# A change to a kernel

A Trainium2 kernel in raw Bass. Each change is traced through the code before it is run; then its result is given, and at the end why.

## The inputs

From the reference program:

~~~python
D_MODEL = 1024
BATCH = 1
SEQ = 256
DEPTH = 1
N_MEM = 256
GRID_W = 64
EPS = 1e-6
ATT_HEADS = 8
ATT_KV_HEADS = 2
ATT_HEAD_DIM = 64
ATT_Q_DIM = ATT_HEADS * ATT_HEAD_DIM
ATT_KV_DIM = ATT_KV_HEADS * ATT_HEAD_DIM
ATT_BLOCK = 128
ROPE_THETA = 10000.0
ROPE_PAIRS_PER_AXIS = ATT_HEAD_DIM // 4
HG_HEADS = 4
HG_HEAD_K = 128
HG_HEAD_V = 128
HG_KEY_DIM = HG_HEADS * HG_HEAD_K
HG_VAL_DIM = HG_HEADS * HG_HEAD_V
HG_CHUNK = 32
MIX_WIDTH = ATT_Q_DIM + HG_VAL_DIM
IN_SPLITS = (ATT_Q_DIM, ATT_KV_DIM, ATT_KV_DIM, HG_KEY_DIM, HG_KEY_DIM, HG_KEY_DIM, HG_VAL_DIM, HG_VAL_DIM)
N_IN = ATT_Q_DIM + 2 * ATT_KV_DIM + 3 * HG_KEY_DIM + 2 * HG_VAL_DIM
X_HEADS = 4
X_HEAD_DIM = D_MODEL // X_HEADS
D_FF = 2816
CONV_W = 3
CHUNK = 64
Q_BLOCK = 128
RMS_EPS = 1e-6
MAX_STREAM_OFFSET_CHUNKS = 512
DA_HEADS = 8
DA_HEAD_DIM = 64
DA_QK_WIDTH = DA_HEADS * 2 * DA_HEAD_DIM
DA_V_DIM = 2 * DA_HEAD_DIM
DA_V_WIDTH = DA_HEADS * DA_V_DIM
MLA_HEADS = 8
MLA_Q_RANK = 384
MLA_KV_RANK = 256
def setup_inputs(seed=0):
    out = dict(first_inputs(seed))
    for name, value in second_inputs(seed + 1).items():
        if name != "x":
            out[name + "_2"] = value
    return out
def setup_inputs(seed=0):
    import zlib
    import numpy as np
    out = dict(_drawn_inputs(seed))
    spreads = {}
    factors = {'q_norm_g': 8.0,
     'k_norm_g': 6.89,
     'conv_b': 3.45,
     'lambda_q1_2': 64.0,
     'lambda_k1_2': 5.265,
     'lambda_q2_2': 36.04,
     'lambda_k2_2': 27.048,
     'da_subln_2': 13.831,
     'q_a_norm_2': 8.0,
     'kv_a_norm_2': 4.694,
     'ln_ffn_post_2': 2.782}
    for name, (base, spread) in spreads.items():
        noise = np.random.default_rng([zlib.crc32(name.encode()), seed]).standard_normal(out[name].shape)
        drawn = base * np.exp(spread * noise) if base else spread * noise
        out[name] = jnp.asarray(drawn.astype(out[name].dtype))
    for name, factor in factors.items():
        out[name] = (out[name] * factor).astype(out[name].dtype)
    return out
~~~

## The kernel

This version passes the check below. Parts that the changes do not touch are left out, as marked.

~~~python
from contextlib import ExitStack
import numpy as np
import concourse.bass as bass
from concourse import mybir
F32 = mybir.dt.float32
F32R = mybir.dt.float32r
BF16 = mybir.dt.bfloat16
I32 = mybir.dt.int32
ALU = mybir.AluOpType
ACT = mybir.ActivationFunctionType
AX = mybir.AxisListType
P = 128
S = 256
D = 1024
KT = D // P
R = S // P
EPS = 1e-6
ATT_HEADS, ATT_KV, ATT_DIM = 8, 2, 64
HG_HEADS, HG_DIM = 4, 128
X_HEADS, X_DIM = 4, 256
FF = 2816
FF_TILES = FF // P
FF_STEP = 256
# ... lines 24 to 74 left out
    for level in range(LEVELS - 1):
# ... lines 76 to 78 left out
class Banks:
# ... lines 80 to 84 left out
    def take(self, pe, key, bank, readers=1):
        if self.releases[bank]:
            pe.wait_ge(self.emptied[bank], self.releases[bank])
        self.uses[bank] += 1
        self.releases[bank] += readers
        self.at[key] = (bank, self.uses[bank], self.releases[bank])
    def full(self, key):
        bank, use, _ = self.at[key]
        return self.filled[bank], use
    def empty_but_last(self, key):
        bank, _, done = self.at[key]
        return self.emptied[bank], done - 1
    def empty(self, key):
        bank, _, done = self.at[key]
        return self.emptied[bank], done
    def fill(self, key):
        return self.filled[self.at[key][0]]
    def release(self, key):
        return self.emptied[self.at[key][0]]
def build(nc, a, out):
    ctx = ExitStack()
    with ctx:
        def sb(name, shape, dt=F32):
            return ctx.enter_context(nc.sbuf_tensor("sb_" + name, shape, dt))
# ... lines 109 to 115 left out
        B, B_AT = [], []
# ... lines 117 to 125 left out
        TA, TB = ([sb(n + part, [P, KT * S], F32R) for part in ("hi", "lo")] for n in ("ta", "tb"))
        cst = sb("cst", [P, C_END])
        masks = sb("masks", [P, LEVELS - 1, P])
        ident_col = sb("col", [P, P + COL_END])
# ... lines 130 to 136 stand in the diff
        neghalf = sb("neghalf", [P, 32])
        posi = sb("posi", [P, R], I32)
        ident = ident_col[:, 0:P]
# ... lines 140 to 148 left out
        def pair(T, at=0, k=KT, n=S):
            return tuple(v3(part, at, k, n) for part in T)
        x = v3(XR, 0, R, D)
        rows = v3(B[0], 0, R, D)
        hT1, memT, mixT, hTx, oxT, hTf1 = pair(TA), pair(TB), pair(TA), pair(TB), pair(TA), pair(TB)
        QKV = 768
        qkv = v3(B[1], 0, R, QKV)
# ... lines 156 to 158 left out
        NS = HG_HEADS * S
# ... lines 160 to 164 left out
        rtmp = B[0]
        rec, recsq = v3(B[0], 0, R, 512), v3(B[0], R * 512, R, 512)
        mem = v3(B[8], 0, R, D)
# ... lines 168 to 197 left out
        tcq, tsq, tck, tsk = (sb(n, [P, R, ATT_DIM]) for n in ("tcq", "tsq", "tck", "tsk"))
        lamv = SG[:, 256:512].rearrange("p (v d) -> p v d", v=4)
        bank = [ctx.enter_context(nc.psum_tensor(f"ps{i}", [P, 512], F32)) for i in range(8)]
        G, M = [0, 1, 2, 3], [4, 5, 6, 7]
        banks = Banks([sem(f"filled{i}") for i in range(8)], [sem(f"emptied{i}") for i in range(8)])
        stats = {}
# ... lines 204 to 241 left out
        def gain_at(name):
            return COL_GAIN + KT * GAINS.index(name)
        named = {}
        def s(name):
            if name not in named:
                named[name] = sem(name)
            return named[name]
# ... lines 249 to 323 left out
        for name, loads, _, _ in chunks:
# ... lines 325 to 331 left out
        pieces, pieces_of = [], {}
        def piece(name, src, k0=0):
# ... lines 334 to 375 left out
        first = settle_in_turn(("w_xo0", "w_xo1"), TURN1_PLACES, 0)
        e = settle_ffn(1, TURN1_PLACES, first)
        settle(("qa0", "qa1"), [e[i] for i in (8, 4, 5, 1, 2, 0, 3, 6)])
        first = settle_in_turn(("w_proj_b_20", "w_proj_b_21", "w_o_20", "w_o_21"), TURN2_PLACES, 0)
# ... lines 380 to 398 left out
        reached = {}
        block = ctx.enter_context(nc.Block())
        @block.tensor
        def _(pe):
# ... lines 403 to 436 left out
            def gemm_rows(name, T, part=None, into=None):
                _, _, k, n = chunks[index[name]]
                count = len(pieces_of[name])
                lo, end = {None: (0, count), 0: (0, count // 2), 1: (count // 2, count)}.get(part, part)
                keys = [f"{name}.{r}" for r in range(R)]
# ... lines 442 to 482 left out
            def xo_piece(k, r, held):
# ... lines 484 to 486 left out
                keys = [f"w_xo{c}.{r}" for c in range(2)]
# ... lines 488 to 503 left out
            def turn_rows(name, src, r, half, b, ready, readers):
# ... lines 505 to 510 left out
                mm.then_inc(banks.fill(key), 1)
# ... lines 512 to 519 left out
            def cols_half(name, T, half, js=(0, 1)):
                key = f"{name}.{half}"
                for j in js:
# ... lines 523 to 529 left out
                    if j == 1:
                        mm.then_inc(banks.fill(key), 1)
                    piece_used(m, mm, key if j == 1 else None)
            def turn(key, src, tiles, b, readers):
                banks.take(pe, key, b, readers)
                for j, k in enumerate(tiles):
                    for r in range(R):
# ... lines 537 to 564 stand in the diff
                base = T[:, head * S + r * P:head * S + (r + 1) * P]
                dims = [[2 * h, P // (2 * h)], [NS + h, 2]] + ([[1, h]] if h > 1 else [])
                return bass.AP(base.tensor, base.offset, [list(base.ap[0])] + dims)
            def level(n):
# ... lines 569 to 613 left out
            turned_tiles("mem_norm_g")
# ... lines 615 to 640 left out
            def attend(name, units, ready, scores, values, spans, fill):
                for step in range(units + 2):
                    if step < units:
                        if step == 0:
                            ready()
                        key = f"{name}.s{step}"
                        banks.take(pe, key, M[step % 2], R)
                        scores(step, bank[M[step % 2]]).then_inc(banks.fill(key), 1)
                    run(*fill.get((step, "scored"), ()))
                    if 1 <= step <= units:
                        u = step - 1
                        pe.wait_ge(s(f"{name}_probs"), u + 1)
                        key = f"{name}.t{u}"
                        banks.take(pe, key, M[2])
                        for kt in range(2):
                            for r in range(R):
                                if kt * P < spans[r]:
                                    mm = pe.transpose(
                                        bank[M[2]][:, kt * S + r * P:kt * S + (r + 1) * P],
                                        probs[:, u % 4, r * S + kt * P:r * S + (kt + 1) * P], ident)
                        mm.then_inc(banks.fill(key), 1)
                    run(*fill.get((step, "turned"), ()))
                    if step >= 2:
                        u = step - 2
                        pe.wait_ge(*banks.empty(f"{name}.t{u}"))
                        key = f"{name}.o{u}"
                        banks.take(pe, key, M[3])
                        mm = values(u, bank[M[3]], probsT[:, u % 2, :])
                        mm.then_inc(banks.fill(key), 1)
                    run(*fill.get((step, "valued"), ()))
                    reached[f"{name}.{step}"] = piece_at[0]
            def values_T(v, u_cols, u, o, pT, spans, part=0):
                n = len(u_cols)
                w = u_cols[0][1]
                for j, (c, w) in enumerate(u_cols):
                    for kt in range(2):
                        q0 = 0 if kt * P < spans[0] else P
# ... lines 678 to 683 left out
            def scores1(p):
                keys = [f"att1.s{2 * p + i}" for i in range(2)]
# ... lines 686 to 705 left out
            def values1(p):
# ... lines 707 to 717 left out
                mm.then_inc(banks.fill(key), 1)
# ... lines 719 to 741 left out
            for p in range(ATT_HEADS // 2):
                operand(p, f"att1.o{p}")
# ... lines 744 to 750 stand in the diff
            def readyx():
                for c in range(2):
# ... lines 753 to 773 left out
            def ffn(f, T, second_pass, norm):
                second_pass({6: lambda: turn_norm_rows(norm, 0, 0, M[0]), 7: lambda: turn_norm_rows(norm, 0, 1, M[1])})
                first = (f"f{f}.in0", f"f{f}.in1")
# ... lines 777 to 1054 left out
        def _(sp):
            def load(name):
                for before in raw_before[name]:
                    sp.wait_ge(*lo_done(pieces_of[before][-1]))
                _, loads, _, n = chunks[index[name]]
# ... lines 1060 to 1068 stand in the diff
                if before is not None:
                    sp.wait_ge(s(before), 4)
# ... lines 1071 to 1077 stand in the diff
                    if n in gain_before:
                        row_gain(*gain_before[n])
# ... lines 1080 to 1083 left out
            sp.dma_start(mem, a["mem"].rearrange("(r p) n -> p r n", p=P)).then_inc(s("mem_in"), 16)
# ... lines 1085 to 1093 left out
        def _(pool):
            done = [0]
            def step(ins):
                done[0] += 1
                ins.then_inc(s("pool_step"), 1)
                pool.wait_ge(s("pool_step"), done[0])
            def rstd(name, waits, ms, dim, r_out):
                for w in waits:
                    pool.wait_ge(*w)
                step(pool.tensor_scalar(ms, ms, 1.0 / dim, EPS, ALU.mult, ALU.add))
                pool.tensor_tensor(r_out, ms, neghalf[:, 0:ms.shape[1]], ALU.pow).then_inc(s(f"{name}_rstd"), 1)
            def rstd_of(name):
                rstd(name, [(s(f"{name}_sq"), R)], stats[name][0], DIM[name], stats[name][1])
            def rstd_post(name):
                pool.wait_ge(s(f"{name}_sq"), 4)
                m = stats[name][0]
# ... lines 1110 to 1128 stand in the diff
                    if n > 0:
                        pool.wait_ge(*total_done(d, n))
                    two = totals(d, n).rearrange("p (n two) -> p n two", two=2)
# ... lines 1132 to 1137 stand in the diff
            for r in range(R):
                rstd_rows("w_xo", r)
# ... lines 1140 to 1148 left out
            for n, name in enumerate(ROPE2_ORDER):
# ... lines 1150 to 1155 left out
                dst, units = rope2_out(name)
# ... lines 1157 to 1160 left out
                pool.tensor_tensor(o[:, :, 0], o[:, :, 0], t[:, :, 1], ALU.add).then_inc(s("rope2"), 1)
                pool.tensor_tensor(o[:, :, 1], o[:, :, 1], t[:, :, 0], ALU.add).then_inc(s("rope2"), 1)
# ... lines 1163 to 1180 left out
        def _(act):
# ... lines 1182 to 1189 left out
            def ahead(upto):
                while hi_at[0] < min(upto, len(pieces)):
# ... lines 1192 to 1199 stand in the diff
                        act.wait_ge(*used_at[piece_before[m]])
                    if (name, home[m]) in lent_after:
                        act.wait_ge(*lent_after[name, home[m]])
                    act.activation(piece_pair(m)[0], src, ACT.Copy).then_inc(s("hi_done"), 1)
            def ahead_of(name, n):
                ahead(pieces_of[name][0] + n)
            def pre_norm(name, src, waits, T, gain, between, added=None, before=None):
                if added:
                    before()
                for r in range(R):
                    if not added:
                        for w in waits[r]:
                            act.wait_ge(*w)
                        act.activation(rows[:, r, :], src[:, r, :], ACT.Square,
                                       accum_out=stats[name][0][:, r:r + 1]).then_inc(s(f"{name}_sq"), 1)
                    else:
                        for c in range(2):
                            act.wait_ge(s(added), 2 * r + c + 1)
                            q = slice(c * 512, (c + 1) * 512)
                            act.activation(rows[:, r, q], src[:, r, q], ACT.Square,
                                           accum_out=stats[name][0][:, 2 * c + r:2 * c + r + 1]
                                           ).then_inc(s(f"{name}_sq"), 1)
                between()
                for m in range(4):
                    key = f"{name}.{m}"
                    act.wait_ge(*banks.full(key))
                    for j in range(2):
                        k = 2 * m + j
                        i = act.activation(T[0][:, k, :], bank[M[m]][:, j * S:(j + 1) * S], ACT.Copy,
                                           scale=COL[:, gain + k:gain + k + 1])
                    i.then_inc(banks.release(key), 1)
# ... lines 1231 to 1238 left out
            pre_norm("pre_mix_g", x, [[(s(f"x_in{r}"), 16)] for r in range(R)], hT1, gain_at("pre_mix_g"), first_tiles)
# ... lines 1240 to 1255 left out
            def forget_hfb():
# ... lines 1257 to 1264 left out
            def gather_keys(n):
# ... lines 1266 to 1271 left out
                for d in range(2):
                    dst = keys_at[n % 2].rearrange("p (b two h) -> p b two h", two=2, h=h)[:, :, d, :]
                    act.activation(dst, side(KD, d, h, d), ACT.Copy).then_inc(s("scan_keys"), 1)
            for d, n in enumerate(("ff", "fb")):
                act.wait_ge(s(f"{n}_ready"), 2)
                for half in range(2):
                    lo = d * NS + half * 512
# ... lines 1279 to 1328 left out
            def attend(name, units, spans, fill):
# ... lines 1330 to 1390 left out
            def post(name, keys, first=0):
                for i, key in enumerate(keys, first):
                    act.wait_ge(*banks.full(key))
                    act.activation(rows[:, i % 2, (i // 2) * 512:(i // 2 + 1) * 512],
                                   bank[banks.at[key][0]][:, :], ACT.Square,
                                   accum_out=stats[name][0][:, i:i + 1]).then_inc(s(f"{name}_sq"), 1)
            def post_rows(name, between=lambda: None):
                keys = [f"{name}{c}.{r}" for c in range(2) for r in range(R)]
# ... lines 1399 to 1403 left out
            def square_rows(name, c, r, src):
                squared[0] += 1
                act.activation(squares(squared[0]), src, ACT.Square, accum_out=stats[name][0][:, 2 * c + r:2 * c + r + 1]
                               ).then_inc(s(f"{name}_sq"), 1)
            def post_rows_of(name, key, c, r):
                act.wait_ge(*banks.full(key))
                square_rows(name, c, r, bank[banks.at[key][0]][:, :])
# ... lines 1411 to 1414 left out
            def tiles_hi(name, T, gain, r, half):
                key = f"{name}.{r}{half}"
                act.wait_ge(*banks.full(key))
                for j in range(4):
                    k = 4 * half + j
                    i = act.activation(T[0][:, k, r * P:(r + 1) * P], bank[banks.at[key][0]][:, j * P:(j + 1) * P],
                                       ACT.Copy, scale=COL[:, gain + k:gain + k + 1])
                i.then_inc(banks.release(key), 1)
            def into_ffn(f, post, norm, T, gain):
# ... lines 1424 to 1441 stand in the diff
                for half in range(2):
                    tiles_hi(norm, T, gain, 1, half)
# ... lines 1444 to 1498 left out
            norm, gain = "ln_mix_pre_2", gain_at("ln_mix_pre_2")
# ... lines 1500 to 1632 left out
        def _(dve):
# ... lines 1634 to 1637 left out
            def own():
                dve.wait_ge(s("dve_step"), done[0])
            def step(ins):
                mark(ins)
                own()
# ... lines 1643 to 1646 left out
            def ahead(upto):
                while lo_at[0] < min(upto, len(pieces)):
                    m = lo_at[0]
                    lo_at[0] += 1
                    dve.wait_ge(s("hi_done"), m + 1)
                    high, low = piece_pair(m)
# ... lines 1653 to 1668 stand in the diff
                    dve.wait_ge(*banks.empty_but_last(key))
                    o = bank[M[m]]
                    for j in range(2):
                        k = 2 * m + j
                        i = dve.scalar_tensor_tensor(T[1][:, k, :], o[:, j * S:(j + 1) * S],
                                                     COL[:, gain + k:gain + k + 1], T[0][:, k, :].bitcast(F32),
                                                     ALU.mult, ALU.subtract)
                    i.then_inc(banks.release(key), 1)
            def lo_of(key, T, m, gain=None):
# ... lines 1678 to 1682 left out
                else:
                    i = dve.scalar_tensor_tensor(low, o, gain, high.bitcast(F32), ALU.mult, ALU.subtract)
                i.then_inc(banks.release(key), 1)
# ... lines 1686 to 1691 stand in the diff
            two = "p (d h) -> p d h"
            step(dve.tensor_tensor(lb_max.rearrange(two, d=2), raw[:, :, 0], raw[:, :, 1], ALU.max))
# ... lines 1694 to 1700 stand in the diff
            dve.wait_ge(s("pos_in"), 16)
            dve.wait_ge(s("const_in"), 16)
# ... lines 1703 to 1723 left out
            dve.tensor_reduce(lam_dot, lamv[:, 0:4:2, :], AX.X, ALU.add).then_inc(s("lam_dots"), 1)
# ... lines 1725 to 1740 left out
            forget("ff", 0)
            ahead_of("hfb", 5)
# ... lines 1743 to 1749 stand in the diff
            def keep_level(n):
                for b in range(2):
                    key = f"level{n}.{b}"
                    src = psum(key).rearrange("p (b n) -> p b n", n=P)
                    if n == 0 or n == LEVELS:
                        dst = (Adiag if n == 0 else Aoff)[:, 4 * b:4 * b + 4, :]
                        dve.tensor_copy(dst, src).then_inc(banks.release(key), 1)
                    else:
                        dve.wait_ge(*banks.empty(f"level{n - 1}.{b}"))
                        dve.copy_predicated(Adiag[:, 4 * b:4 * b + 4, :],
                                            masks[:, n - 1:n, :].bitcast(I32).to_broadcast([P, 4, P]),
                                            src).then_inc(banks.release(key), 1)
# ... lines 1762 to 1773 left out
            def double_queries(n):
                h = 1 << n
                for b in range(2):
                    dve.wait_ge(*banks.full(f"level{n + 1}.{b}"))
# ... lines 1778 to 1787 left out
                dve.wait_ge(*banks.empty(f"hq.{half}"))
            for d in range(2):
# ... lines 1790 to 1799 stand in the diff
            for n in range(6):
                next_level(n)
            for r in range(R):
                dve.wait_ge(s("qk1_squares"), r + 1)
                dve.tensor_reduce(stats["qk1"][0][:, r * 10:(r + 1) * 10],
                                  rtmp[:, r * 640:(r + 1) * 640].rearrange("p (h d) -> p h d", d=64),
                                  AX.X, ALU.add).then_inc(s("qk1_sq"), 1)
            def heads(t):
                return t.rearrange("p (h d) -> p h d", d=64)
            def table(t, n):
                return t.unsqueeze(1).to_broadcast([P, n, 64])
            def rope1_turn(r):
                z = qkv[:, r, 0:640]
                t = rtmp[:, r * 640:(r + 1) * 640]
                dve.wait_ge(s("qk1_sq"), r + 1)
                mark(dve.tensor_tensor(heads(t[:, 0:512]), heads(z[:, 0:512]), table(tsq[:, r, :], 8), ALU.mult))
                mark(dve.tensor_tensor(heads(t[:, 512:640]), heads(z[:, 512:640]), table(tsk[:, r, :], 2), ALU.mult))
                mark(dve.tensor_tensor(heads(z[:, 0:512]), heads(z[:, 0:512]), table(tcq[:, r, :], 8), ALU.mult))
                mark(dve.tensor_tensor(heads(z[:, 512:640]), heads(z[:, 512:640]), table(tck[:, r, :], 2), ALU.mult))
                own()
                zp, tp = z.rearrange("p (i two) -> p i two", two=2), t.rearrange("p (i two) -> p i two", two=2)
                mark(dve.tensor_tensor(zp[:, :, 0], zp[:, :, 0], tp[:, :, 1], ALU.add))
# ... lines 1822 to 1828 stand in the diff
                                  f[:, 0:8].unsqueeze(2).to_broadcast([P, 8, 64]), ALU.mult).then_inc(s("rope1"), 1)
                for kv in range(2):
                    k = dve.tensor_tensor(kdup[:, r, kv * P:(kv + 1) * P].rearrange("p (two d) -> p two d", two=2),
                                          z[:, 512 + kv * 64:576 + kv * 64].unsqueeze(1).to_broadcast([P, 2, 64]),
# ... lines 1833 to 1843 stand in the diff
            for r in range(R):
# ... lines 1845 to 1848 left out
            for r in range(R):
                dve.wait_ge(s("rec_squares"), r + 1)
                dve.tensor_reduce(stats["rec"][0][:, r * 4:(r + 1) * 4],
                                  recsq[:, r, :].rearrange("p (h d) -> p h d", d=P), AX.X,
                                  ALU.add).then_inc(s("rec_sq"), 1)
# ... lines 1854 to 1856 left out
            def finish_rec():
                dve.wait_ge(s("rec_rstd"), 1)
                for r in range(R):
                    dve.wait_ge(*banks.empty(f"rec.{r}"))
# ... lines 1861 to 1867 stand in the diff
                        if spans[0] == S:
                            dve.tensor_reduce(smax[name][:, R * n:R * n + R],
                                              z.rearrange("p (r k) -> p r k", r=R), AX.X, ALU.max,
                                              negate=True).then_inc(s(f"{name}_max"), 1)
                        else:
                            for r in range(R):
                                dve.tensor_reduce(smax[name][:, R * n + r:R * n + r + 1],
                                                  z[:, r * S:r * S + spans[r]], AX.X, ALU.max,
                                                  negate=True).then_inc(s(f"{name}_max"), 1)
                        dve.wait_ge(*banks.empty(f"{name}.s{n}"))
                        d = ssum[name][:, R * n:R * n + R]
                        step(dve.reciprocal(d, d))
                        for r in range(R):
# ... lines 1881 to 1892 stand in the diff
                                      psum(f"att1.s{u}").rearrange("p (r k) -> p r k", r=R), AX.X, ALU.max,
# ... lines 1894 to 1907 left out
            for p in range(ATT_HEADS // 2):
# ... lines 1909 to 1915 left out
                ahead(first1 + 2 * p + 4)
            take_att1(3)
# ... lines 1918 to 1930 stand in the diff
                        dve.wait_ge(*banks.empty(keys[2 * c + r]))
                        q = slice(c * 512, (c + 1) * 512)
                        dve.scalar_tensor_tensor(x[:, r, q], rows[:, r, q], stats[name][1][:, r:r + 1], x[:, r, q],
                                                 ALU.mult, ALU.add).then_inc(s(f"{name}_added"), 1)
# ... lines 1935 to 1947 stand in the diff
                q = slice(c * 512, (c + 1) * 512)
                dve.tensor_tensor(rows[:, r, q], psum(key), ROWG[:, q], ALU.mult).then_inc(banks.release(key), 1)
            def added_rows(name, keys, r):
                dve.wait_ge(s(f"{name}_rstd"), r + 1)
                for c in range(2):
                    dve.wait_ge(*banks.empty(keys[c]))
                    q = slice(c * 512, (c + 1) * 512)
                    dve.scalar_tensor_tensor(x[:, r, q], rows[:, r, q], stats[name][1][:, r:r + 1], x[:, r, q],
                                             ALU.mult, ALU.add).then_inc(s(f"{name}_added"), 1)
            def norm_rows(name, added, r):
                dve.wait_ge(s(f"{name}_rstd"), r + 1)
# ... lines 1959 to 1963 left out
            def tiles_lo(name, T, gain, r, half):
                key = f"{name}.{r}{half}"
                dve.wait_ge(*banks.empty_but_last(key))
                for j in range(4):
                    k = 4 * half + j
                    i = dve.scalar_tensor_tensor(T[1][:, k, r * P:(r + 1) * P],
                                                 bank[banks.at[key][0]][:, j * P:(j + 1) * P],
                                                 COL[:, gain + k:gain + k + 1],
                                                 T[0][:, k, r * P:(r + 1) * P].bitcast(F32), ALU.mult, ALU.subtract)
                    i.then_inc(s(f"{name}_T") if j < 3 else banks.release(key), 1)
# ... lines 1974 to 1993 stand in the diff
                ahead_of(in1, 4)
# ... lines 1995 to 1997 left out
            def ffn_out(f, i, g, val, waits, prod_sem, made):
# ... lines 1999 to 2001 left out
                if i >= FF_TS:
                    dve.wait_ge(*used_at[pieces_of[f"f{f}.d{i - FF_TS}"][-1]])
# ... lines 2004 to 2028 left out
            def conv_taps(i, g, j):
                key = f"f1.{'gv'[j]}{i}"
                o = bank[banks.at[key][0]]
                for last in range(2):
                    for c in range(2):
# ... lines 2034 to 2036 left out
                        if last == 0:
                            dve.wait_ge(s("ffn1_mid"), i * 4 + 2 * j + 2)
                            dst, src = conv[g][:, t, 1:S], u[:, 0:S - 1]
                        else:
                            dve.wait_ge(s("ffn1_tap"), i * 6 + 3 * j + c + 1)
                            dst, src = conv[g][:, t, 0:S - 1], u[:, 1:S]
# ... lines 2043 to 2048 left out
            norm, gain = "ln_mix_pre_2", gain_at("ln_mix_pre_2")
# ... lines 2050 to 2073 left out
            def rotate(z):
                n = rotated[0]
                item = ROPE2_ORDER[n]
                dst, units = rope2_out(item)
# ... lines 2078 to 2096 left out
            for name, dst, n in (("cq", cq, Q_RANK), ("ckv", ckv, KV_RANK)):
                if name == "ckv":
                    ahead_of("ka0", 3)
                for r in range(R):
# ... lines 2101 to 2105 left out
                    dve.wait_ge(s(f"{name}_rstd"), 1)
# ... lines 2107 to 2111 left out
            def take_gained(key, T, tiles, gain):
# ... lines 2113 to 2117 left out
                for j, k in enumerate(tiles):
                    i = dve.scalar_tensor_tensor(T[1][:, k, :], o[:, j * S:(j + 1) * S],
                                                 COL[:, gain + k:gain + k + 1], T[0][:, k, :].bitcast(F32),
                                                 ALU.mult, ALU.subtract)
# ... lines 2122 to 2127 stand in the diff
                rotate_bank(f"ka1.{r}", 8)
            ahead_of("va1", 3)
# ... lines 2130 to 2146 left out
            def probs_da(h):
# ... lines 2148 to 2152 left out
                d0, d1 = d[:, 0:R], d[:, R:2 * R]
# ... lines 2154 to 2161 left out
            def normalise_oa(part):
# ... lines 2163 to 2183 left out
            def take_v(c):
# ... lines 2185 to 2188 left out
            def take_a(c, r):
                key = f"w_proj_a_2{c}.{r}"
                dve.tensor_copy(y_a[:, r, c * 512:(c + 1) * 512], psum(key)).then_inc(banks.release(key), 1)
            def oaT_lo(part):
                for m in (2 * part, 2 * part + 1):
                    lo_of(f"oaT.{m}", oaT, m, COL[:, COL_SUBG:COL_SUBG + 1])
            def take_mla(h, o):
# ... lines 2196 to 2203 stand in the diff
                q = slice(c * 512, (c + 1) * 512)
# ... lines 2205 to 2210 left out
                dve.tensor_tensor(m, m, sigb[:, r, q], ALU.add).then_inc(s("merged"), 1)
# ... lines 2212 to 2246 left out
def kernel(**inputs):
# ... lines 2248 to 2250 left out
    tables, masks = shape_tables()
# ... lines 2252 to 2265 left out
~~~

## The check

Each version is built for the chip and then run in the instruction-level simulator with its race detector on. The run must end, and the outputs must be finite and agree with the reference within bounds. A version can fail by a data race, a semaphore race, a deadlock, NaN or inf, wrong values, a read of memory that it has not written, or a refusal by the build. The simulator fills memory that was never written with NaN and refuses most reads of bytes that still belong to an earlier tile.

## Change 1, to the kernel above

~~~diff
--- before.py
+++ after.py
@@ -130,7 +130,6 @@
         COL = ident_col[:, P:]
         ROWG = sb("rowg", [P, D])
         SG = sb("sg", [P, 512])
-        diag = sb("diag", [P, R, P])
         probs = sb("probs", [P, 4, R * S])
         probsT = sb("probsT", [P, 2, 2 * S])
         ST = sb("st", [P, 400])
@@ -537,28 +536,31 @@
                         mm = pe.transpose(bank[b][:, j * S + r * P:j * S + (r + 1) * P],
                                           src[:, r, k * P:(k + 1) * P], ident)
                 mm.then_inc(banks.fill(key), 1)
-            def turn_norm(name, src):
-                pe.wait_ge(s(f"{name}_diag"), R)
+            def turn_norm(name):
+                pe.wait_ge(s(f"{name}_scaled"), 2 * R)
                 for m in range(4):
-                    key = f"{name}.{m}"
-                    banks.take(pe, key, M[m], 2)
+                    turn(f"{name}.{m}", rows, [2 * m, 2 * m + 1], M[m], 2)
+            pe.wait_ge(s("blank"), 1)
+            for cols in (512, 512, 512, 256):
+                pe.matmul(bank[G[3]][:, 0:cols], probs[:, 0, 0:P], probs[:, 0, 0:cols], start=True, stop=True)
+            for m in range(4):
+                banks.take(pe, f"pre_mix_g.{m}", M[m], 2)
+            for r in range(R):
+                for m in range(4):
+                    if m % 2 == 0:
+                        pe.wait_ge(s("pre_mix_g_scaled"), 2 * r + m // 2 + 1)
                     for j in range(2):
                         k = 2 * m + j
-                        for r in range(R):
-                            mm = pe.matmul(bank[M[m]][:, j * S + r * P:j * S + (r + 1) * P],
-                                           src[:, r, k * P:(k + 1) * P], diag[:, r, :], start=True, stop=True)
-                    mm.then_inc(banks.fill(key), 1)
-            def turn_scaled(name):
-                pe.wait_ge(s(f"{name}_scaled"), R)
-                for m in range(4):
-                    turn(f"{name}.{m}", rows, [2 * m, 2 * m + 1], M[m], 2)
-            turn_norm("pre_mix_g", x)
+                        mm = pe.transpose(bank[M[m]][:, j * S + r * P:j * S + (r + 1) * P],
+                                          rows[:, r, k * P:(k + 1) * P], ident)
+                    if r == R - 1:
+                        mm.then_inc(banks.fill(f"pre_mix_g.{m}"), 1)
             turned_tiles("pre_mix_g")
             for half in range(2):
                 cols_half("hff", hT1, half)
             for half in range(2):
                 cols_half("hfb", hT1, half)
-            turn_scaled("mem_norm_g")
+            turn_norm("mem_norm_g")
             for half in range(2):
                 cols_half("hq", hT1, half)
             def halves(T, h, head, r):
@@ -744,7 +746,7 @@
             for c in range(2):
                 gemm_rows(f"w_out{c}", mixT)
             gemm_rows("xkv3", memT, into=M[2:])
-            turn_norm("pre_x_g", x)
+            turn_norm("pre_x_g")
             turned_tiles("pre_x_g")
             for half in range(2):
                 cols_half("w_xq0", hTx, half)
@@ -1060,9 +1062,9 @@
                 for dst, w in loads:
                     first = 0
                     if name == chunks[0][0]:
-                        first = n // 2
+                        first = P
                         sp.dma_start(dst[:, :, 0:first], w[:, 0:first].rearrange("(k p) n -> p k n", p=P)
-                                     ).then_inc(s("first_half_in"), 16)
+                                     ).then_inc(s("first_piece_in"), 16)
                     sp.dma_start(dst[:, :, first:], w[:, first:].rearrange("(k p) n -> p k n", p=P)
                                  ).then_inc(raw_sem[name], 16)
             def row_gain(name, before=None):
@@ -1071,7 +1073,7 @@
                 sp.dma_start(ROWG[:, :], a[name].partition_broadcast(P)).then_inc(s("rowg"), 16)
             names = [c[0] for c in chunks]
             gain_before = {"aq": ("post_mix_g", None), "w_xo0": ("post_x_g", "w_out_added"),
-                           "f1.d0": ("post_ffn_g", "w_xo_added"), "ka0": ("ln_mix_post_2", "ffn1_added"),
+                           "f1.d0": ("post_ffn_g", "w_xo_added"), "ga0": ("ln_mix_post_2", "ffn1_added"),
                            "f2.d0": ("ln_ffn_post_2", "w_o_2_added")}
             def load_all(names):
                 for n in names:
@@ -1110,19 +1112,22 @@
                 step(pool.tensor_tensor(m[:, 0:2], m[:, 0:2], m[:, 2:4], ALU.add))
                 rstd(name, [], m[:, 0:2], D, stats[name][1])
             def rstd_rows(name, r):
-                pool.wait_ge(s(f"{name}_sq"), 2 * (r + 1))
                 m, o = stats[name]
                 m, more, o = m[:, r:r + 1], m[:, R + r:R + r + 1], o[:, r:r + 1]
-                step(pool.tensor_tensor(m, m, more, ALU.add))
+                pool.wait_ge(s(f"{name}_sq"), 2 * r + 1)
                 step(pool.tensor_scalar(m, m, 1.0 / D, EPS, ALU.mult, ALU.add))
+                pool.wait_ge(s(f"{name}_sq"), 2 * (r + 1))
+                step(pool.tensor_scalar(m, more, 1.0 / D, m, ALU.mult, ALU.add))
                 pool.tensor_tensor(o, m, neghalf[:, 0:1], ALU.pow).then_inc(s(f"{name}_rstd"), 1)
             step(pool.memset(neghalf[:, :], -0.5))
-            rstd_of("pre_mix_g")
+            for r in range(R):
+                sums, rstds = (t[:, r:r + 1] for t in stats["pre_mix_g"])
+                rstd("pre_mix_g", [(s("pre_mix_g_sq"), r + 1)], sums, D, rstds)
             pool.dma_start(posi[:, :], a["positions_2"].rearrange("(r p) -> p r", p=P),
                           allow_slow_non_contiguous=True).then_inc(s("pos_in"), 16)
             pool.dma_start(SG[:, :], a["row_vectors"].partition_broadcast(P)).then_inc(s("sg_in"), 16)
             rstd_of("mem_norm_g")
-            pool.wait_ge(s("mem_norm_g_scaled"), R)
+            pool.wait_ge(s("mem_norm_g_scaled"), 2 * R)
             for d, name in enumerate(("ff", "fb")):
                 pool.wait_ge(s(f"{name}_ready"), 2)
                 for n in range(LEVELS - 2):
@@ -1132,6 +1137,18 @@
                     pool.tensor_tensor(totals(d, n + 1), two[:, :, 0], two[:, :, 1], ALU.mult
                                        ).then_inc(s("totals"), 1)
             rstd_of("qk1")
+            def heads(t):
+                return t.rearrange("p (h d) -> p h d", d=64)
+            z, t = qkv[:, 1, 0:640], rtmp[:, 640:1280]
+            zp, tp = (v.rearrange("p (i two) -> p i two", two=2) for v in (z, t))
+            for src, dst, tables in ((z, t, (tsq, tsk)), (z, z, (tcq, tck))):
+                for table, lo, n in zip(tables, (0, 512), (8, 2)):
+                    q = slice(lo, lo + 64 * n)
+                    pool.tensor_tensor(heads(dst[:, q]), heads(src[:, q]), table[:, 1:2, :].to_broadcast([P, n, 64]),
+                                       ALU.mult).then_inc(s("rope1_mul"), 1)
+            pool.wait_ge(s("rope1_mul"), 4)
+            for a_, b_ in ((0, 1), (1, 0)):
+                pool.tensor_tensor(zp[:, :, a_], zp[:, :, a_], tp[:, :, b_], ALU.add).then_inc(s("rope1_added"), 1)
             rstd_of("rec")
             rstd_post("w_out")
             rstd_post("pre_x_g")
@@ -1192,8 +1209,8 @@
                     m = hi_at[0]
                     hi_at[0] += 1
                     name, src, _ = pieces[m]
-                    if m < 2:
-                        act.wait_ge(s("first_half_in"), 16)
+                    if m == 0:
+                        act.wait_ge(s("first_piece_in"), 16)
                     else:
                         act.wait_ge(raw_sem[name], raw_count[name])
                     if piece_before[m] is not None:
@@ -1424,18 +1441,17 @@
                 q0, q1 = f"{post}0", f"{post}1"
                 in0, in1 = f"f{f}.in0", f"f{f}.in1"
                 ahead_of(q1, 4)
+                ahead_of(in0, 1)
                 post_rows_of(post, f"{q0}.0", 0, 0)
-                ahead_of(in0, 1)
                 post_rows_of(post, f"{q1}.0", 1, 0)
-                ahead_of(in0, 2)
                 norm_rows_of(norm, f"{post}_added", 0)
                 ahead_of(in0, 4)
-                post_rows_of(post, f"{q0}.1", 0, 1)
                 for half in range(2):
                     tiles_hi(norm, T, gain, 0, half)
                 ahead_of(in1, 1)
+                post_rows_of(post, f"{q0}.1", 0, 1)
                 post_rows_of(post, f"{q1}.1", 1, 1)
-                ahead_of(in1, 2)
+                ahead_of(in1, 3)
                 norm_rows_of(norm, f"{post}_added", 1)
                 ahead_of(in1, 4)
                 take_rows(f"{in0}.0", first_rows[:, 0, :])
@@ -1653,16 +1669,14 @@
                     dve.tensor_tensor(low, pieces[m][1], high.bitcast(F32), ALU.subtract).then_inc(s("lo_done"), 1)
             def ahead_of(name, n):
                 ahead(pieces_of[name][0] + n)
-            def pre_norm(name, T, gain, before, between):
+            def pre_norm(name, src, T, gain, before, between):
                 before()
-                dve.wait_ge(s(f"{name}_rstd"), 1)
                 for r in range(R):
-                    rstd = stats[name][1][:, r:r + 1]
-                    if name == "mem_norm_g":
-                        dve.tensor_scalar(rows[:, r, :], mem[:, r, :], rstd, None, ALU.mult
+                    dve.wait_ge(s(f"{name}_rstd"), r + 1 if name == "pre_mix_g" else 1)
+                    for c in range(2):
+                        q = slice(c * 512, (c + 1) * 512)
+                        dve.tensor_scalar(rows[:, r, q], src[:, r, q], stats[name][1][:, r:r + 1], None, ALU.mult
                                           ).then_inc(s(f"{name}_scaled"), 1)
-                    else:
-                        dve.tensor_scalar(diag[:, r, :], ident, rstd, None, ALU.mult).then_inc(s(f"{name}_diag"), 1)
                 between()
                 for m in range(4):
                     key = f"{name}.{m}"
@@ -1686,6 +1700,7 @@
             def split_out(high, low, o):
                 step(dve.tensor_copy(high, o))
                 return dve.tensor_tensor(low, o, high.bitcast(F32), ALU.subtract)
+            dve.memset(probs[:, 0, :], 0.0).then_inc(s("blank"), 1)
             dve.wait_ge(s("col_in"), 16)
             raw = COL[:, COL_LB:COL_LB + 16].rearrange("p (d l h) -> p d l h", d=2, l=2)
             e = lb_e.rearrange("p (d l h) -> p d l h", d=2, l=2)
@@ -1694,7 +1709,7 @@
             for l in range(2):
                 dve.tensor_tensor(e[:, :, l], raw[:, :, l], lb_max.rearrange(two, d=2),
                                   ALU.subtract).then_inc(s("lb_shift"), 1)
-            pre_norm("pre_mix_g", hT1, gain_at("pre_mix_g"), lambda: None, lambda: ahead_of("hff", 1))
+            pre_norm("pre_mix_g", x, hT1, gain_at("pre_mix_g"), lambda: None, lambda: ahead_of("hff", 1))
             ahead_of("hff", 4)
             dve.wait_ge(s("const_in"), 16)
             dve.tensor_copy(mask_rows[:, :], cst[:, C_QROW:C_QROW + 2 * P]).then_inc(s("mask_ready"), 1)
@@ -1743,7 +1758,7 @@
             def forget_hfb():
                 ahead_of("hq", 3)
                 forget("fb", 1)
-            pre_norm("mem_norm_g", memT, gain_at("mem_norm_g"), lambda: None, forget_hfb)
+            pre_norm("mem_norm_g", mem, memT, gain_at("mem_norm_g"), lambda: None, forget_hfb)
             dve.wait_ge(s("k_ready"), 4)
             dve.tensor_tensor(kdiag, KD[:, 0:NS], KD[:, NS:2 * NS], ALU.add).then_inc(s("kdiag"), 1)
             ahead_of("hq", 5)
@@ -1790,10 +1805,13 @@
                 dve.tensor_tensor(QD[:, (1 - d) * NS:(2 - d) * NS], hq, FD[:, d * NS:(d + 1) * NS], ALU.mult
                                   ).then_inc(s("scan_q"), 1)
             def next_level(n):
-                ahead(reached[f"level{n}"] + 1)
+                if n < 6:
+                    ahead(reached[f"level{n}"] + 1)
                 if 0 < n < LEVELS:
                     double_queries(n - 1)
                 keep_level(n)
+                if n >= 6:
+                    ahead(reached[f"level{n}"] + 1)
                 if n < LEVELS - 1:
                     double_keys(n)
             dve.wait_ge(s("masks_in"), 16)
@@ -1822,7 +1840,10 @@
                 mark(dve.tensor_tensor(zp[:, :, 1], zp[:, :, 1], tp[:, :, 0], ALU.add))
             def rope1_scale(r):
                 z = qkv[:, r, 0:640]
-                own()
+                if r == 0:
+                    own()
+                else:
+                    dve.wait_ge(s("rope1_added"), 2)
                 dve.wait_ge(s("qk1_rstd"), 1)
                 f = stats["qk1"][1][:, r * 10:(r + 1) * 10]
                 dve.tensor_tensor(heads(z[:, 0:512]), heads(z[:, 0:512]),
@@ -1833,11 +1854,12 @@
                                           f[:, 8 + kv:9 + kv].unsqueeze(2).to_broadcast([P, 2, 64]), ALU.mult)
                 k.then_inc(s("rope1"), 1)
             ahead(reached["level5"] + 2)
+            next_level(6)
+            ahead(reached["level6"] + 2)
             rope1_turn(0)
-            next_level(6)
+            ahead(reached["level6"] + 3)
+            next_level(7)
             rope1_scale(0)
-            rope1_turn(1)
-            next_level(7)
             rope1_scale(1)
             next_level(8)
             dve.tensor_copy(B[2][:, 4 * S:6 * S], psum("k1T")).then_inc(banks.release("k1T"), 1)
@@ -1861,7 +1883,7 @@
                     g = rec[:, r, :].rearrange("p (h d) -> p h d", d=P)
                     f = stats["rec"][1][:, r * 4:(r + 1) * 4].unsqueeze(2).to_broadcast([P, HG_HEADS, P])
                     dve.tensor_tensor(g, g, f, ALU.mult).then_inc(s("rec_rows"), 1)
-            def attend(name, units, spans, take, fill):
+            def attend(name, units, spans, take, fill, limit):
                 for n in range(units + 2):
                     if n < units:
                         z = psum(f"{name}.s{n}")
@@ -1881,12 +1903,12 @@
                             p = probs[:, n % 4, r * S:r * S + spans[r]]
                             i = dve.tensor_scalar(p, p, d[:, r:r + 1], None, ALU.mult)
                         i.then_inc(s(f"{name}_probs"), 1)
-                    for f, *args in fill.get(n, ()):
-                        f(*args)
                     if n >= 2:
                         u = n - 2
                         take(u, psum(f"{name}.o{u}")).then_inc(banks.release(f"{name}.o{u}"), 1)
-                    ahead(reached[f"{name}.{n}"] + 2)
+                    for f, *args in fill.get(n, ()):
+                        f(*args)
+                    ahead(min(reached[f"{name}.{n}"] + 2, limit))
             def max1(p):
                 for u in (2 * p, 2 * p + 1):
                     dve.tensor_reduce(smax["att1"][:, R * u:R * u + R],
@@ -1918,13 +1940,14 @@
             for m in range(2):
                 lo_of(f"recT.{m}", mixT, 2 + m)
             ahead_of("w_out1", 4)
-            def residual(name, keys, loads):
+            def residual(name, keys, loads, between):
                 dve.wait_ge(s("rowg"), 16 * loads)
                 for i, key in enumerate(keys):
                     c, r = i // 2, i % 2
                     q = slice(c * 512, (c + 1) * 512)
                     dve.wait_ge(s(f"{name}_sq"), i + 1)
                     dve.tensor_tensor(rows[:, r, q], psum(key), ROWG[:, q], ALU.mult).then_inc(banks.release(key), 1)
+                between()
                 dve.wait_ge(s(f"{name}_rstd"), 1)
                 for r in range(R):
                     for c in range(2):
@@ -1935,13 +1958,13 @@
             def quarters(name):
                 return [f"{name}{c}.{r}" for c in range(2) for r in range(R)]
             ahead_of("xkv3", 2)
-            residual("w_out", quarters("w_out"), 1)
-            pre_norm("pre_x_g", hTx, gain_at("pre_x_g"),
+            residual("w_out", quarters("w_out"), 1, lambda: ahead_of("xkv3", 3))
+            pre_norm("pre_x_g", x, hTx, gain_at("pre_x_g"),
                      lambda: ahead_of("xkv3", 4), lambda: ahead_of("w_xq0", 2))
             ahead_of("w_xq0", 6)
             def take_x(h, o):
                 return split_out(*(t[:, 2 * h:2 * h + 2, :] for t in oxT), o.rearrange("p (j n) -> p j n", n=S))
-            attend("attx", X_HEADS, (S, S), take_x, {})
+            attend("attx", X_HEADS, (S, S), take_x, {}, pieces_of["f1.in0"][0] + 1)
             def scaled(name, key, c, r, loads):
                 dve.wait_ge(s("rowg"), 16 * loads)
                 dve.wait_ge(s(f"{name}_sq"), 2 * r + c + 1)
@@ -1974,20 +1997,19 @@
             def into_ffn(f, post, norm, T, gain, loads):
                 q0, q1 = f"{post}0", f"{post}1"
                 in0, in1 = f"f{f}.in0", f"f{f}.in1"
-                ahead_of(q1, 3)
-                scaled(post, f"{q0}.0", 0, 0, loads)
                 ahead_of(q1, 4)
                 ahead_of(in0, 1)
+                scaled(post, f"{q0}.0", 0, 0, loads)
                 scaled(post, f"{q1}.0", 1, 0, loads)
                 added_rows(post, (f"{q0}.0", f"{q1}.0"), 0)
-                ahead_of(in0, 2)
                 norm_rows(norm, f"{post}_added", 0)
+                ahead_of(in0, 3)
                 for half in range(2):
                     tiles_lo(norm, T, gain, 0, half)
+                ahead_of(in0, 4)
+                ahead_of(in1, 1)
                 scaled(post, f"{q0}.1", 0, 1, loads)
-                ahead_of(in0, 4)
                 scaled(post, f"{q1}.1", 1, 1, loads)
-                ahead_of(in1, 1)
                 added_rows(post, (f"{q0}.1", f"{q1}.1"), 1)
                 ahead_of(in1, 3)
                 norm_rows(norm, f"{post}_added", 1)
@@ -2122,6 +2144,7 @@
                 i.then_inc(banks.release(key), 1)
             take_gained("cqT.0", cqT, [0, 1], COL_QA)
             take_gained("cqT.1", cqT, [2], COL_QA)
+            ahead_of("va0", 1)
             take_gained("ckvT", ckvT, [0, 1], COL_KVA)
             ahead_of("va0", 3)
             for r in range(R):
@@ -2196,8 +2219,8 @@
                 return split_out(*(t[:, h, :] for t in obT), o[:, 0:S])
             oaT_lo(0)
             attend("mla", MLA_HEADS, (P, S), take_mla,
-                   {0: [(take_v, 1), (normalise_oa, 1)], 2: [(oaT_lo, 1)], 5: [(take_a, 0, 0)], 6: [(take_a, 0, 1)],
-                    9: [(take_a, 1, 0), (take_a, 1, 1)]})
+                   {0: [(take_v, 1)], 1: [(normalise_oa, 1)], 2: [(oaT_lo, 1)], 5: [(take_a, 0, 0)], 6: [(take_a, 0, 1)],
+                    9: [(take_a, 1, 0), (take_a, 1, 1)]}, pieces_of["w_proj_b_20"][0] + 2)
             ahead_of("w_proj_b_20", 4)
             ahead_of("w_proj_b_21", 4)
             def merge_rows(c, r):
~~~

### Trace

1. Hunks, in order.
- `diag` is dropped (1 KiB per partition freed).
- PE: `turn_norm(name)` transposes `rows` after `{name}_scaled` >= 4. Four dummy matmuls read `probs[:, 0]` into bank 3 after `blank`. The `pre_mix_g` turn is unrolled by r and m over banks 4-7.
- SP: the first chunk splits at column 128 (`first_piece_in`), and the `ln_mix_post_2` gain load moves from `ka0` to `ga0`.
- Pool: `rstd_rows` is reordered, `pre_mix_g` rstd goes per row, the `mem_norm_g_scaled` count becomes 4, and rope of row 1 is added (`rope1_mul`, `rope1_added`).
- ACT: `first_piece_in` for piece 0 only; `into_ffn` is reordered.
- DVE: `pre_norm` scales into `rows`; `probs` memset; level 6-8 order; `rope1_scale`; `attend` gets `limit` and later fills; `residual` gets `between`; `into_ffn`, `va0` and `mla` fills are reordered.

2. Dummy matmuls. `dve.memset(probs[:, 0, :], 0.0).then_inc(s("blank"), 1)` writes 512 fp32 columns; PE waits `blank` >= 1 and reads columns 0:128 and 0:cols, cols at most 512. No unwritten byte is read. Output is at most 512 fp32, one bank. Could the junk in bank 3 disturb a later group? Nothing reads it, and the Trainium skill's PSUM page has `first_mm` clear the bits and overwrite; it also says matmuls complete in program order. A later PE group opening in bank 3 is therefore safe. No earlier reader of bank 3 exists. Closed.

3. The `pre_mix_g` turn. DVE increments in order (r,c): 1, 2, 3, 4. PE waits `2 * r + m // 2 + 1` at m=0 and m=2: r=0 gives 1 and 2, r=1 gives 3 and 4. m=0,1 read k=0..3, columns 0-511 (c=0); m=2,3 read k=4..7 (c=1). Correct halves. Fill comes once per bank at r=1, after j=1. `banks.take(..., 2)` is made once per key, and the readers are ACT and DVE, as before.
Who loads `ident` before the transposes? DVE passes `dve.wait_ge(s("col_in"), 16)` before any scaled increment, so PE is behind it. Closed.

4. `rows` as scaled buffer. ACT writes Square into `rows[:, r, :]`; does DVE overwrite it too soon? `pre_mix_g_sq` >= r+1 gates Pool, whose rstd reaches r+1, and DVE waits `r + 1`. Ordered per row. The `mem_norm_g` squares rewrite `rows` on ACT after ACT waited `banks.full` of all four `pre_mix_g` keys, so PE's reads are done. DVE waits mem rstd 1, which Pool gives after `sq` >= R.
For `pre_x_g`, ACT squares over `rows[:, r, q]` follow `w_out_added`; `rstd_post` waits 4; DVE then scales x. The x that DVE itself added is complete, because ACT waited on the added increments that feed this rstd. PE waits 4 = 2R scaled. Closed.

5. Removed waits. `_diag` waits leave with their increments in the printed code. Pool's `mem_norm_g_scaled` wait is 2R=4, and two rows by two halves give 4. No printed line still names `diag`.

6. `rstd` for single rows: `sums` is [P,1], `neghalf[:, 0:1]` matches it, and `step` orders the in-place scale before the pow. Row 1's Square writes another column of the stats. Closed.

7. `rstd_rows`. Wait 2r+1, then m = m/D + EPS, wait 2r+2, then `tensor_scalar(m, more, 1.0 / D, m, ALU.mult, ALU.add)` gives more/D + m. Are the increments in that order? `post_rows_of` runs (0,0), (1,0), (0,1), (1,1), storing columns 0, 2, 1, 3. At r=1, wait 3 covers column 1 and wait 4 covers column 3. The pointer scalar m is [P,1] in SBUF, its earlier write waited for by `step`. Mathematically the same as before.

8. First piece. Piece 0 waits `first_piece_in`; piece 1 onward waits `raw_sem`. Formerly pieces 0 and 1 shared n//2 columns, which fits pieces of 128 columns for n=512 (four pieces by `ahead_of("hff", 4)`), so 128 columns cover piece 0. The piece geometry is left out. `raw_sem` still has one increment per load.

9. Pool rope for row 1. `rstd_of("qk1")` waits `qk1_sq` >= 2, so DVE's reduce of `rtmp[:, 640:1280]` is over before Pool overwrites it; ACT's reads of `qkv` came earlier through `qk1_squares`. First trip: t = z times sine tables, lo=0 (8 heads) and lo=512 (2 heads). Second trip: z times cosine tables in place. Does the second trip write z before the first has read it? Each Q7 core serves its own 16 partitions and, per the Trainium skill's GPSIMD page, starts the next instruction after finishing its own share; no partition is shared, so on the chip the first trip has likely read z by then, but no wait stands between the two trips.
`rope1_mul` reaches 4 before the adds. The adds touch z even and z odd separately. DVE waits `rope1_added` 2 and `qk1_rstd` 1 before scaling row 1. Operands are all SBUF. The table writers are left out; DVE formerly used them after the same reduces without another printed wait.

10. Reuse of `rtmp` as `rec`. Row 1 of `t` (640-1280) overlaps `rec` and `recsq`. DVE passes `rope1_added` in `rope1_scale(1)` before `next_level(8)`, so anything depending on the last level is after Pool. The PE lines between are left out.

11. Level order. DVE now takes level 7 before `rope1_scale(0)`. Could PE wait on `rope1` before level 7? The old order released row 1 only after level 7, and one `k1T` bank is copied after level 8; a PE wait on row 0 alone would be needed for a cycle, and that code is left out. Moving `ahead` behind `keep_level` for n>=6 is backed by `ahead(reached["level5"] + 2)` and `ahead(reached["level6"] + 3)`. Real counts are not printed.

12. `into_ffn`. DVE needs in0 piece 0 before `scaled` of q0.0; ACT makes it before its first post. Neither waits on the other's later work. ACT then waits `added` 0, which DVE reaches. ACT makes in0 4 before `tiles_hi`; DVE's 3 follow `norm_rows`. ACT makes in1 1 before q0.1; DVE takes it before `scaled` q0.1. ACT's in1 3 precedes `norm_rows_of(…, 1)`; DVE needs in1 3 before its `norm_rows` in both versions. Slot owners (`piece_before`) are left out; four G banks serve the four quarters, so an early bank release is not needed.

13. `attend` limits: the `attx` cap is in0+1, beyond all of `w_xo`, and `into_ffn` continues. The `mla` cap is `w_proj_b_20`+2, then `ahead_of` 4. Take before fill: at n=9 o7 is issued by PE before it can need the last releases, unless an unseen fill needs one earlier. `normalise_oa` at n=1 still precedes `oaT_lo` at 2. Both remaining printed calls pass `limit`.

14. Gain load at `ga0`: if that chunk follows `ka0`, the load is merely later, and `ffn1_added` >= 4 still protects ROWG. Chunk order is left out. `between` with xkv3 3 depends on ACT's `before`, left out.

15. Weighing. No printed line shows a fault. The riskiest new access is Pool's rewrite of `rtmp` and `qkv` row 1, closed by the `qk1_sq` >= 2 wait on one side and `dve.wait_ge(s("rope1_added"), 2)` on the other. What remains is a possible cycle among unseen piece slots or PE fills, which would be a deadlock. The forecast is a pass.

Verdict before the run: it passes the check (chance of passing: 77 in 100).

### Result

The version passed the check. It also gave the right result on a Trainium2 chip.

## Why change 1 passed

A near version deadlocked:

~~~text
DeadlockException: Deadlock detected!
simulate(): machine quiescent with 11 timeline(s) still parked — deadlock:
  Core 0: DVE waits for ACT, ACT waits for DVE.
  Core 0: DVE is stuck at I-8851 (TensorTensor, kernel.py:1669): hi_done (Sem207) is 67 and must be >= 68. ACT I-7122 (Activation, kernel.py:1220) would add 1, but comes 3 instructions after I-7117, where ACT is stuck; 211 more instructions would add to it.
  Core 0: ACT is stuck at I-7117 (Activation, kernel.py:1423): w_xo_added (Sem156) is 0 and must be >= 1. DVE I-8862 (TensorScalarPtr, kernel.py:1978) would add 1, but comes 6 instructions after I-8851, where DVE is stuck; 3 more instructions would add to it.
[cut]
~~~

From that version to this one:

~~~diff
--- before.py
+++ after.py
@@ -1884,5 +1884,5 @@
                     f = stats["rec"][1][:, r * 4:(r + 1) * 4].unsqueeze(2).to_broadcast([P, HG_HEADS, P])
                     dve.tensor_tensor(g, g, f, ALU.mult).then_inc(s("rec_rows"), 1)
-            def attend(name, units, spans, take, fill):
+            def attend(name, units, spans, take, fill, limit):
                 for n in range(units + 2):
                     if n < units:
@@ -1909,5 +1909,5 @@
                     for f, *args in fill.get(n, ()):
                         f(*args)
-                    ahead(reached[f"{name}.{n}"] + 2)
+                    ahead(min(reached[f"{name}.{n}"] + 2, limit))
             def max1(p):
                 for u in (2 * p, 2 * p + 1):
@@ -1965,5 +1965,5 @@
             def take_x(h, o):
                 return split_out(*(t[:, 2 * h:2 * h + 2, :] for t in oxT), o.rearrange("p (j n) -> p j n", n=S))
-            attend("attx", X_HEADS, (S, S), take_x, {})
+            attend("attx", X_HEADS, (S, S), take_x, {}, pieces_of["f1.in0"][0] + 1)
             def scaled(name, key, c, r, loads):
                 dve.wait_ge(s("rowg"), 16 * loads)
@@ -2221,5 +2221,5 @@
             attend("mla", MLA_HEADS, (P, S), take_mla,
                    {0: [(take_v, 1)], 1: [(normalise_oa, 1)], 2: [(oaT_lo, 1)], 5: [(take_a, 0, 0)], 6: [(take_a, 0, 1)],
-                    9: [(take_a, 1, 0), (take_a, 1, 1)]})
+                    9: [(take_a, 1, 0), (take_a, 1, 1)]}, pieces_of["w_proj_b_20"][0] + 2)
             ahead_of("w_proj_b_20", 4)
             ahead_of("w_proj_b_21", 4)
~~~

The easiest place to break was the piece handshake between ACT and DVE around `attx` and the first `into_ffn`. The change delays ACT: `ahead_of(in0, 2)` before `norm_rows_of` is gone, so ACT has made one `f1.in0` piece when it waits for `w_xo_added`. DVE adds to that semaphore only in `added_rows`, after `attend("attx", ...)`.

The near version's DVE called `ahead(reached[f"{name}.{n}"] + 2)` uncapped. Its message shows DVE at the TensorTensor of `ahead`, needing `hi_done` 68 with 67 present, and ACT needing `w_xo_added` 1 with 0 present. `dve.wait_ge(s("hi_done"), m + 1)` makes that piece index 67, most likely the second `f1.in0` piece; the message does not name the piece or the calling loop, and both the `attx` and the `mla` call differ, but ACT's wait on `w_xo_added` points to the `attx` call.

Now `ahead(min(reached[f"{name}.{n}"] + 2, limit))` with `pieces_of["f1.in0"][0] + 1` stops DVE after the one piece ACT makes before its wait. `into_ffn` then asks for `ahead_of(in0, 1)` and defers `ahead_of(in0, 3)` until after `added_rows`.

In the kernel before the change, ACT's `ahead_of(in0, 2)` stood before that wait. The rule comes from the code: neither engine may wait for a piece the other makes only after its own answer.

The trace in hindsight. The decision rested on steps 12 and 13. Step 12 rightly matched `ahead_of(in0, 1)` on both engines and placed DVE's three pieces after `norm_rows`. Step 13 saw the `attx` cap but never tied it to ACT's removed `ahead_of(in0, 2)`, most likely the reason the cap is needed. Steps 8, 9, 10, 11, 12, 13 and 14 rested partly on left-out lines; step 12's use of four G banks and step 2's claim that bank 3 has no earlier reader are guesses. The pass settles, for the simulator, the doubts over level order, gain load and fills; the correct chip result is a separate run.

To carry over. When a reorder removes an early `ahead_of` on one of two engines that prepare the same pieces, check every look-ahead of the other engine, loop calls included, against the count made before the first engine's next wait on it.
